# A change to a kernel

A Trainium2 kernel in raw Bass. Each change is traced through the code before it is run; then its result is given, and at the end why.

## The inputs

From the reference program:

~~~python
D_MODEL = 1024
BATCH = 1
SEQ = 256
DEPTH = 2
HEAD_DIM = 64
HEADS_PER_GROUP = 8
DILATION_GROUPS = ((128, 1), (512, 4), (2048, 16))
N_GROUPS = len(DILATION_GROUPS)
ATTN_WIDTH = N_GROUPS * HEADS_PER_GROUP * HEAD_DIM
ATTN_OUT_WIDTH = HEADS_PER_GROUP * HEAD_DIM
CONV_CH = D_MODEL
CONV_WIDTH = 31
D_FF = ((8 * D_MODEL // 3 + 255) // 256) * 256
IN_WIDTH = 3 * ATTN_WIDTH + 2 * CONV_CH + 2 * D_MODEL
ROPE_THETA = 10000.0
Q_BLOCK = 128
EPS = 1e-6
NEG = -1e30
RNN_WIDTH = 1024
RNN_BLOCKS = 16
RNN_CONV = 4
LRU_C = 8.0
NSA_HEADS = 16
NSA_KV_HEADS = 4
GQA_REP = NSA_HEADS // NSA_KV_HEADS
CMP_BLOCK = 32
CMP_STRIDE = 16
CMP_HIDDEN = 128
SLC_BLOCK = 64
SLC_TOPK = 4
WINDOW = 256
Q_CHUNK = 64
FORCE_BONUS = 1.0e4
ROPE_THETA_2 = 500000.0
ROPE_DIM = HEAD_DIM // 4
SC_WIDTH = D_MODEL
SC_CONV = 3
D_FF_2 = 2816
FFN_CONV = 3
NEG_2 = -1e30
AB_SPLITS = (RNN_WIDTH, RNN_WIDTH, NSA_HEADS * HEAD_DIM) + (NSA_KV_HEADS * HEAD_DIM,) * 6 + (3 * NSA_HEADS,)
def setup_inputs(seed=0):
    out = dict(first_inputs(seed))
    for name, value in second_inputs(seed + 1).items():
        if name != "x":
            out[name + "_2"] = value
    return out
def setup_inputs(seed=0):
    import zlib
    import numpy as np
    out = dict(_drawn_inputs(seed))
    spreads = {}
    factors = {'ffn1_norm': 2.679,
     'mix_norm': 3.199,
     'q_norm': 8.0,
     'k_norm': 8.0,
     'conv_ln_g': 2.694,
     'ffn2_norm': 3.201,
     'norm_ffn_post_2': 3.105,
     'lru_b_r_2': 8.0,
     'lru_b_i_2': 8.0,
     'cmp_pe_k_2': 45.493,
     'cmp_pe_v_2': 8.0,
     'sc_conv_b_2': 6.031,
     'ffn_conv_b_2': 3.492}
    for name, (base, spread) in spreads.items():
        noise = np.random.default_rng([zlib.crc32(name.encode()), seed]).standard_normal(out[name].shape)
        drawn = base * np.exp(spread * noise) if base else spread * noise
        out[name] = __import__('jax').numpy.asarray(drawn.astype(out[name].dtype))
    for name, factor in factors.items():
        out[name] = (out[name] * factor).astype(out[name].dtype)
    return out
~~~

## The kernel

This version passes the check below. Parts that the changes do not touch are left out, as marked.

~~~python
import math
from contextlib import ExitStack
import numpy as np
import concourse.bass as bass
from concourse import mybir
ALU = mybir.AluOpType
ACT = mybir.ActivationFunctionType
F32 = mybir.dt.float32
F32R = mybir.dt.float32r
X_AXIS = mybir.AxisListType.X
P = 128
D_MODEL = 1024
SEQ = 256
DEPTH = 2
KT = D_MODEL // P
TT = SEQ // P
D_FF = 2816
FT = D_FF // P
HD = 64
# ... lines 20 to 27 left out
NSA_HEADS = 16
NSA_KV = 4
NSA_REP = NSA_HEADS // NSA_KV
NSA_TILES = NSA_HEADS * HD // P
RNN_TAPS = 4
SHORT_TAPS = 3
CMP_BLOCK = 32
CMP_STRIDE = 16
N_CMP = (SEQ - CMP_BLOCK) // CMP_STRIDE + 1
HALF_BLOCK = CMP_STRIDE // 2
CMP_ROOM = 32
# ... lines 39 to 49 stand in the diff
        self.count, self.now, self.per, self.before = {}, None, {}, {}
    def next(self, sem, k=1):
        self.count[sem.name] = n = self.count.get(sem.name, 0) + k
        return n if self.now is None else self.now * self.per[sem.name] + n
    def last(self, sem):
        return self.count[sem.name]
    def skip(self, sem, k):
        self.count[sem.name] = self.count.get(sem.name, 0) + k
    def turn(self, i, per):
        self.now, self.per = i, {sem.name: k for sem, k in per}
        self.before = {name: self.count.get(name, 0) for name in self.per}
    def turned(self, number):
        for name, k in self.per.items():
            asked = self.count.get(name, 0) - self.before[name]
            assert asked == k, (name, asked, k)
            self.count[name] = self.before[name] + k * number
        self.now = None
def vector_columns():
    at, n = {}, 0
# ... lines 69 to 80 left out
        at[name, 0] = n
# ... lines 82 to 85 left out
for _name, _width in (("mean_all", P), ("one", 1), ("eps", 1),
                      ("identity", P), ("mean_head", P), ("rot", P), ("rot16", P),
                      ("dup0", P), ("dup1", P), ("rotdup0", P), ("rotdup1", P),
# ... lines 89 to 95 stand in the diff
def residue_order():
    return np.arange(SEQ).reshape(SEQ // 4, 2, 2).transpose(1, 0, 2).reshape(-1)
def shape_tables():
    t = {}
    eye = np.eye(P, dtype=np.float64)
    t["identity"] = eye
# ... lines 102 to 113 left out
    for par in range(2):
        pick = np.zeros((2, 1))
        pick[par] = 1.0
# ... lines 117 to 131 left out
    for q in range(TT):
        i = order[q * P:(q + 1) * P][:, None]
        own = order[q * P:(q + 1) * P][None, :]
        blocks = []
        for (window, dil), keys in zip(((128, 1), (512, 4), (2048, 16)), (order[None, :], own, own)):
            ok = ((i - keys) % dil == 0) & (np.abs(i - keys) // dil <= window // (2 * dil))
            blocks.append(np.where(ok, 0.0, NEG))
        t[f"mask{q}"] = np.concatenate(blocks, 1)
        i = q * P + np.arange(P)[:, None]
        t[f"causal{q}"] = np.where(np.arange((q + 1) * P)[None, :] <= i, 0.0, NEG)
        end = np.arange(N_CMP)[None, :] * CMP_STRIDE + CMP_BLOCK - 1
# ... lines 143 to 149 stand in the diff
def build(nc, x_in, weights, vecs_in, tables_in, bv_in, mod_in, out):
    with ExitStack() as ctx:
        def sb(name, *shape, dt=F32):
            return ctx.enter_context(nc.sbuf_tensor(name, [P, *shape], dt))
        def sem(name):
            return ctx.enter_context(nc.semaphore(name))
# ... lines 156 to 165 left out
        tabs = sb("tabs", N_TAB)
        gate_a = sb("gate_a", 2, SEQ)
        hid_hi_all = sb("hid_hi", NSA_KV * (2 * HALF_BLOCK + P), dt=F32R)
        hid_lo_all = sb("hid_lo", NSA_KV * (2 * HALF_BLOCK + P), dt=F32R)
        hid_hi = hid_hi_all[:, 0:2 * SEQ].rearrange("p (a b) -> p a b", a=2)
        hid_lo = hid_lo_all[:, 0:2 * SEQ].rearrange("p (a b) -> p a b", a=2)
# ... lines 172 to 181 stand in the diff
        rsum = sb("rsum", 2 * TT * NSA_HEADS)
        rrec = sb("rrec", 2 * TT * NSA_HEADS)
        ARENA = 20750
        arena = sb("arena", ARENA)
# ... lines 186 to 197 left out
        conv = take(KT, SEQ)
# ... lines 199 to 222 left out
        th = take(KT, SEQ)
        hk = take(NSA_KV * N_CMP)
# ... lines 225 to 231 stand in the diff
        s2 = kcs_row[:, 0:1024].rearrange("p (a b) -> p a b", a=2)
# ... lines 233 to 236 left out
        pt2 = mod_w_row[:, 0:1024].rearrange("p (a b) -> p a b", a=2)
# ... lines 238 to 246 left out
        bank = [ctx.enter_context(nc.psum_tensor(f"bank{i}", [P, 512], F32)) for i in range(8)]
# ... lines 248 to 252 left out
        def tab(name):
            at, width = TABLES[name]
            return tabs[:, at:at + width]
        def vec(name, l, k=0, width=1):
            at = VEC[name, l] + k
            return vecs[:, at:at + width]
        def rows(ap, n):
            return ap[:, None, :].broadcast_to([P, n, ap.shape[-1]])
        def cols(ap, n):
            return ap[:, :, None].broadcast_to([P, ap.shape[1], n])
# ... lines 263 to 273 left out
        hi_ready = sem("weight_high_parts_ready")
        lo_ready = [sem(f"weight_low_part_ready{i}") for i in range(SPLIT)]
# ... lines 276 to 278 left out
        dve_link = sem("dve_result_written")
# ... lines 280 to 289 left out
        gate_ready = sem("activated_gate_ready")
        gate_copied = sem("gate_tile_copied")
        gate_convolved = sem("gate_tile_convolved")
        hid_ready = sem("hidden_tile_ready")
# ... lines 294 to 298 left out
        hm_root = sem("head_root_ready")
# ... lines 300 to 306 stand in the diff
        conv_ready = sem("convolution_ready")
# ... lines 308 to 340 left out
        decay_ready = sem("decay_ready")
# ... lines 342 to 349 stand in the diff
        kcs_ready = sem("doubled_kv_ready")
# ... lines 351 to 381 left out
        def _(sp):
# ... lines 383 to 391 left out
            with sp.Fori(1, whole) as i:
                for n in range(RAW):
                    sp.wait_ge(lo_ready[n % SPLIT], i * (RAW // SPLIT) + (n // SPLIT + 1 - RAW // SPLIT))
                    tile = weights[bass.ds(i * RAW + n, 1)].rearrange("a p w -> (a p) w")
                    sp.dma_start(w_raw[:, n, :], tile).then_inc(w_full[n], 16)
            for n in range(whole * RAW, N_TILES):
                sp.wait_ge(lo_ready[n % SPLIT], (n - RAW) // SPLIT + 1)
# ... lines 399 to 403 left out
        def _(pool):
            for n in range(DEPTH * MOD_PARTS * KT):
                if n >= MOD_BUF:
                    pool.wait_ge(mod_w_used, n - MOD_BUF + 1)
                pool.dma_start(mod_w[:, n % MOD_BUF, :], mod_in[n]).then_inc(mod_w_full[n % MOD_BUF], 16)
        @block.tensor
        def _(pe):
# ... lines 411 to 414 left out
            def mm(o, lhs, rhs, start=True, stop=True, sig=None, share=False):
                ins = pe.matmul(o, lhs, rhs, start=start, stop=stop, skip_group_check=share)
                if sig is not None:
                    ins.then_inc(sig, 1)
                elif state["release"]:
                    ins.then_inc(w_used, 1)
                    state["release"] = False
                return ins
            def slot():
                n = state["tile"] % SPLIT
                pe.wait_ge(lo_ready[n], w.next(lo_ready[n]))
# ... lines 426 to 466 left out
            def column_pair(each=None, frees="pair", order=range(KT), between=None):
                b = pair_bank(frees)
                if each is h_ready:
                    normed_pair(b)
                    return
                column(half(b, 0), each, order=order)
                if between is not None:
                    between()
                column(half(b, 1), sig=pair_full, order=order)
# ... lines 476 to 480 left out
            def ffn(mod=False):
                def down(j, par, last=False):
                    n = slot()
                    pe.wait_ge(hid_ready, w.next(hid_ready))
                    for m in range(KT):
                        product(half(m // 2, m % 2), n, m, hid_hi[:, par, :], hid_lo[:, par, :],
# ... lines 487 to 508 stand in the diff
                mm(o, h_lo[:, kt, tok], w_hi[:, n, at], False, False, share=True)
                mm(o, h_hi[:, kt, tok], w_lo[:, n, at], False, last, sig, share=True)
# ... lines 511 to 530 left out
            def turn(o, src, sig=None):
                ins = pe.transpose(o, src, tab("identity"))
                if sig is not None:
                    ins.then_inc(sig, 1)
            def first_mixer(l):
                if l == 0:
# ... lines 537 to 546 stand in the diff
                    owed[k] = None
# ... lines 548 to 555 left out
                def spread_roots(i):
# ... lines 557 to 559 left out
                    for c in range(2):
                        for qt in range(TT):
                            for par in range(2):
                                at = (c * TT + qt) * 2 + par
                                mm(bank[6][par * HD:(par + 1) * HD, (c * TT + qt) * P:(c * TT + qt + 1) * P],
                                   head_roots[:, i % 2, at:at + 1].broadcast_to([P, HD]), tab("identity"),
                                   sig=spread_full if (c, qt, par) == (1, TT - 1, 1) else None)
                for i in range(QT):
# ... lines 568 to 578 stand in the diff
                        spread_roots(QT - 2)
# ... lines 580 to 589 stand in the diff
                    hd, qt = u // TT, u % TT
# ... lines 591 to 599 left out
                def turns(u):
# ... lines 601 to 624 left out
                column_pair()
                pe.wait_ge(ytm_ready, w.next(ytm_ready))
                for qt in range(TT):
# ... lines 628 to 640 stand in the diff
                    n = slot()
# ... lines 642 to 646 left out
                    if i == 1:
                        pe.wait_ge(csq_ready, w.next(csq_ready))
# ... lines 649 to 692 stand in the diff
                        mm(half(2 * kind + g // 2, g % 2), tab(f"dup{g % 2}"),
                           zk[:, kind, (g // 2) * SEQ:(g // 2 + 1) * SEQ],
                           sig=kdup_full if g == NSA_KV - 1 else None)
                column_pair()
                column_pair()
                def q_rotated(i):
                    if i >= 2:
                        pe.wait_ge(qrot_free, w.next(qrot_free))
                    mm(bank[6 + i % 2][:, :], tab("rot16"), qn[:, 2 * i:2 * i + 2, :].rearrange("p a b -> p (a b)"),
                       sig=qrot_full)
                def k_rotated(kind):
                    for g in range(NSA_KV):
                        src = zk[:, kind, (g // 2) * SEQ:(g // 2 + 1) * SEQ]
                        mm(half(g // 2, g % 2), tab(f"dup{g % 2}"), src)
                        mm(half(2 + g // 2, g % 2), tab(f"rotdup{g % 2}"), src,
                           sig=kr_full if g == NSA_KV - 1 else None)
# ... lines 709 to 760 left out
                for qt in range(TT):
                    for par in range(2):
                        for k in range(NSA_HEADS // 2):
                            hd = 2 * k + par
                            g, p0 = hd // NSA_REP, HD * par
                            mm(bank[par][:, k * CMP_ROOM:k * CMP_ROOM + N_CMP], q_half(qn, hd, qt),
                               kcmp[p0:p0 + HD, g * N_CMP:(g + 1) * N_CMP],
                               sig=cs_full if (par, k) == (1, NSA_HEADS // 2 - 1) else None)
# ... lines 769 to 789 left out
                def turns(u):
# ... lines 791 to 833 left out
            def short_conv_mixer():
                for m in range(KT):
                    column_pair(h_ready if m == 0 else None)
                for i in range(KT // 2):
                    column_pair(None, vc_sum)
                for i in range(KT // 2):
# ... lines 840 to 857 stand in the diff
                mean_squares()
# ... lines 859 to 865 stand in the diff
            w = Count()
# ... lines 867 to 873 stand in the diff
                while state["split"] <= min(upto, N_TILES - 1):
                    n = state["split"]
# ... lines 876 to 878 left out
                    act_f(w_hi[:, n % SPLIT, :], w_raw[:, n % RAW, :], ACT.Copy).then_inc(hi_ready, 1)
# ... lines 880 to 890 left out
            def squares(src, ready):
                for kt in range(KT):
                    if kt % 2 == 0 and ready is not None:
                        act.wait_ge(ready, w.next(ready))
                    act_f(work[:, kt, :], src[:, kt, :], ACT.Square).then_inc(sq_ready, 1)
                act.wait_ge(stat_full, w.next(stat_full))
                act_f(rinv[:, :], half(6, 0), ACT.Sqrt, bias=tab("eps")).then_inc(root_ready, 1)
            def norm(ready, shift):
                squares(x, ready)
                for kt in range(KT):
                    act.wait_ge(scaled, w.next(scaled))
                    act_f(h_hi[:, kt, :], work[:, kt, :], ACT.Identity,
                          bias=shift[:, kt:kt + 1] if shift is not None else 0.0).then_inc(h_high, 1)
# ... lines 904 to 908 left out
            def ffn_steps(step):
                t0 = state["tile"]
                high_parts(t0 + 2)
                with act.Fori(0, FT // 2 - 1) as i:
                    w.turn(i, [(pair_full, 2), (gate_convolved, 2 * (step is conv_step)), (w_used, 6)]
                           + [(s, 16) for s in w_full])
                    for j in range(2):
                        step(j, t0 + 3 * j)
                        high_parts(t0 + 3 * j + 5)
                w.turned(FT // 2 - 1)
                state["split"] += 3 * (FT - 4)
                for j in range(FT - 2, FT):
                    step(j % 2, t0 + 3 * j)
                    high_parts(min(t0 + 3 * j + 5, t0 + 3 * FT + 1))
                state["tile"], state["pair"] = t0 + 3 * FT, state["pair"] + FT
            def plain_step(par, t):
                act.wait_ge(pair_full, w.next(pair_full))
                act_f(gate_a[:, par, :], half(UP + par, 0), ACT.Silu).then_inc(gate_ready, 1)
            def conv_step(par, t):
                act.wait_ge(pair_full, w.next(pair_full))
                act_f(fpad[:, par, SHORT_TAPS - 1:], half(UP + par, 0), ACT.Copy).then_inc(gate_copied, 1)
                high_parts(t + 3)
                act.wait_ge(gate_convolved, w.next(gate_convolved))
                act_f(gate_a[:, par, :], gate_a[:, par, :], ACT.Silu).then_inc(gate_ready, 1)
            def heads(count, maxima, per, exponentials, turned, n_turned, beside):
                for u in range(count + 1):
# ... lines 935 to 937 left out
                    if u >= 1:
                        act.wait_ge(pt_full, w.next(pt_full))
                        n = n_turned(u - 1)
                        act_f(turned[:, (u - 1) % 2, 0:n], bank[2 + (u - 1) % 2][:, 0:n], ACT.Copy).then_inc(pt_ready, 1)
                    beside(u)
            def first_mixer(l):
# ... lines 944 to 946 left out
                for m in range(KT):
                    b, _ = next_pair()
                    act_f(gate_a[:, m % 2, :], half(b, 1), ACT.Sigmoid,
                          bias=vec("b_in", l, KT + m)).then_inc(gate_ready, 1)
                    high_parts(state["tile"] + 2)
                def head_root(i):
                    act.wait_ge(hm_full, w.next(hm_full))
                    act_f(head_roots[:, i % 2, :], bank[2][:, 4 * TT * (i % 2):4 * TT * (i % 2 + 1)], ACT.Sqrt,
                          bias=tab("eps")).then_inc(hm_root, 1)
# ... lines 956 to 1033 left out
            def recurrent_nsa_mixer():
# ... lines 1035 to 1107 left out
                for kind, o, ready in ((0, hk, hk_ready), (1, hv, hv_ready)):
                    at = kind * SEQ + NSA_KV
                    src = bank[3][:, at:at + NSA_KV * N_CMP].rearrange("p (n g) -> p g n", g=NSA_KV)
# ... lines 1111 to 1149 left out
            def short_conv_mixer():
                for m in range(KT):
                    b, _ = next_pair()
                    act_f(gate_a[:, m % 2, :], half(b, 0), ACT.Copy).then_inc(gate_copied, 1)
# ... lines 1154 to 1177 left out
            for l in range(DEPTH):
                act.wait_ge(mod_ready, w.next(mod_ready, MOD_PARTS))
# ... lines 1180 to 1183 left out
                ffn_steps(conv_step)
                squares(y, y_down)
# ... lines 1186 to 1192 stand in the diff
                v.scalar_tensor_tensor(tiny[:, 0, :], lam, -1.0, lam, ALU.mult, ALU.max).then_inc(lam_ready, 1)
                v.tensor_scalar(tiny[:, 5, :], lam, -1.0, 0.0, ALU.mult, ALU.max).then_inc(dve_link, 1)
# ... lines 1195 to 1216 left out
                v.memset(fpad[:, :, 0:SHORT_TAPS - 1], 0.0).then_inc(dve_link, 1)
                dve.wait_ge(dve_link, w.next(dve_link))
            def low_parts(upto):
                while state["split"] <= min(upto, N_TILES - 1):
                    n = state["split"]
                    dve.wait_ge(hi_ready, w.next(hi_ready))
                    v.tensor_tensor(w_lo[:, n % SPLIT, :], w_raw[:, n % RAW, :],
                                    w_hi[:, n % SPLIT, :].bitcast(F32), ALU.subtract
                                    ).then_inc(lo_ready[n % SPLIT], 1)
                    state["split"] += 1
# ... lines 1227 to 1284 left out
            def hidden(par):
                g, b = gate_a[:, par, :], UP + par
                dve.wait_ge(gate_ready, w.next(gate_ready))
                v.tensor_tensor(hid_hi[:, par, :], g, half(b, 1), ALU.mult)
                v.tensor_tensor(g, g, half(b, 1), ALU.mult).then_inc(dve_link, 1)
                dve.wait_ge(dve_link, w.next(dve_link))
                v.tensor_tensor(hid_lo[:, par, :], g, hid_hi[:, par, :].bitcast(F32), ALU.subtract
                                ).then_inc(hid_ready, 1)
            def gate_conv(par, j, at_w, at_b):
                dve.wait_ge(gate_copied, w.next(gate_copied))
                g = gate_a[:, par, :]
                for k in range(SHORT_TAPS):
                    src = fpad[:, par, k:k + SEQ]
                    tap = vecs[:, bass.ds(j * SHORT_TAPS + (at_w + k), 1)]
                    if k == 0:
                        ins = v.tensor_scalar(g, src, tap, vecs[:, bass.ds(j + at_b, 1)], ALU.mult, ALU.add)
                    else:
                        ins = v.scalar_tensor_tensor(g, src, tap, g, ALU.mult, ALU.add)
                    if k < SHORT_TAPS - 1:
# ... lines 1304 to 1335 stand in the diff
                for b in range(4):
                    dve.wait_ge(down_full, w.next(down_full))
                    if l is None:
                        v.scalar_tensor_tensor(x[:, 2 * b:2 * b + 2, :], two(bank[b][:, :]), 0.5,
                                               x[:, 2 * b:2 * b + 2, :], ALU.mult, ALU.add).then_inc(x_ready, 1)
                    else:
                        v.tensor_copy(y[:, 2 * b:2 * b + 2, :], two(bank[b][:, :])).then_inc(y_down, 1)
# ... lines 1343 to 1361 left out
            def first_mixer(l):
# ... lines 1363 to 1372 left out
                for m in range(KT):
                    b, free = next_pair(wait=False)
                    dve.wait_ge(gate_ready, w.next(gate_ready))
                    tokens = upad[:, m, CONV_PAD:CONV_PAD + SEQ].rearrange("p (a h l) -> p h a l", h=2, l=2)
                    for r in range(2):
                        at = slice(r * P, (r + 1) * P)
                        ins = v.scalar_tensor_tensor(
                            tokens[:, r], half(b, 0)[:, at].rearrange("p (a l) -> p a l", l=2), vec("b_in", l, m),
                            gate_a[:, m % 2, at].rearrange("p (a l) -> p a l", l=2), ALU.add, ALU.mult)
                    ins.then_inc(free, 1)
# ... lines 1383 to 1391 stand in the diff
                def q_or_k(i):
                    gain, g = "q" if i < QT // 2 else "k", (2 * i % QT) // GT
                    z, t2, root = z_buf[:, i % 2, :], sq_buf[:, i % 2, :], head_roots[:, i % 2, :]
# ... lines 1395 to 1398 left out
                    low_parts(state["tile"] + 2)
                    dve.wait_ge(rot_full, w.next(rot_full))
                    v.scalar_tensor_tensor(two(t2), two(bank[7][:, :]), vec(gain + "_gain_swapped", l, g),
                                           rows(tab("sin"), 2), ALU.mult, ALU.mult).then_inc(rot_free, 1)
# ... lines 1403 to 1412 stand in the diff
                w.skip(pair_full, QT)
                state["pair"] += QT
                advance()
                for i in range(QT):
# ... lines 1417 to 1426 stand in the diff
                    v.tensor_tensor(vt[:, :, i * SEQ:(i + 1) * SEQ], two(bank[b][:, :]),
                                    rows(v_bias[:, i * SEQ:(i + 1) * SEQ], TT), ALU.add).then_inc(free, 1)
                    some_taps(TAPS_V - TAPS_V // 2)
                    low_parts(state["tile"] + 2)
# ... lines 1431 to 1439 stand in the diff
                    v.tensor_tensor_reduce(scores_s[:, u % 2, :], bank[u % 2][:, :], tab(f"mask{qt}"), -SCALE, -4.0 * NEG,
# ... lines 1441 to 1476 left out
                for i in range(KT // 2):
# ... lines 1478 to 1480 left out
                    if i == 1:
# ... lines 1482 to 1485 left out
                        for kt in list(range(GT, KT)) + list(range(GT)):
                            v.tensor_tensor(conv[:, kt, :], conv[:, kt, :], rinv[:, :], ALU.mult).then_inc(cnorm, 1)
                        for kt in range(GT, KT):
# ... lines 1489 to 1495 stand in the diff
                    for c in range(2):
                        m = 2 * i + c
                        ins = v.scalar_tensor_tensor(t[:, c * SEQ:(c + 1) * SEQ], half(b, c), vec("b_conv_proj", l, m),
# ... lines 1499 to 1501 left out
                    v.memset(tiny[:, 7, :], 0.0).then_inc(dve_link, 1)
# ... lines 1503 to 1525 stand in the diff
                    v.scalar_tensor_tensor(o, o, 1.0, vec(name, l, 0, KT), ALU.add, ALU.mult).then_inc(mod_ready, 1)
            def recurrent_nsa_mixer():
                skip_pairs(2)
                v.memset(xpad[:, :, 0:RNN_TAPS - 1], 0.0)
                v.memset(kcs[HD:P, :, :, SEQ - 1:SEQ], 0.0)
# ... lines 1531 to 1538 stand in the diff
                    dve.wait_ge(kdup_full, w.next(kdup_full))
                    for b in range(2):
                        src = two(bank[2 * kind + b][:, :])
                        v.tensor_copy(kcs[0:HD, kind, 2 * b:2 * b + 2, :], src[0:HD])
                        ins = v.tensor_copy(kcs[HD:P, kind, 2 * b:2 * b + 2, 0:SEQ - 1], src[HD:P, :, 1:SEQ])
# ... lines 1544 to 1548 left out
                def rotate_q(i):
                    dve.wait_ge(qrot_full, w.next(qrot_full))
                    t = two(rtmp[:, i % 2, :])
                    v.tensor_tensor(t, two(bank[6 + i % 2][:, :]), rows(tab("sin16"), 2), ALU.mult).then_inc(qrot_free, 1)
# ... lines 1553 to 1572 left out
                def rotate_k(kind):
                    dve.wait_ge(kr_full, w.next(kr_full))
                    for b in range(2):
# ... lines 1576 to 1578 left out
                        v.tensor_tensor(o, two(bank[b][:, :]), rows(tab("cos16"), 2), ALU.mult).then_inc(dve_link, 1)
# ... lines 1580 to 1638 left out
                for g in range(NSA_KV):
                    src = bank[6][:, HD + g * HD:HD + (g + 1) * HD]
                    ins = v.tensor_tensor(v4[:, g], rows(src, NSA_REP), cols(tab("own_rep"), HD), ALU.mult)
                ins.then_inc(cmp_ready, 1)
                for qt in range(TT):
                    dve.wait_ge(cs_full, w.next(cs_full))
                    by_parity = scc.rearrange("p (h par) n -> p par h n", par=2)
                    for par in range(2):
                        src = bank[par][:, 0:NSA_HEADS // 2 * CMP_ROOM].rearrange(
# ... lines 1648 to 1664 left out
                    v.scalar_tensor_tensor(rc, rc, tab(f"seen{qt}"), gate, ALU.mult, ALU.mult).then_inc(dve_link, 1)
# ... lines 1666 to 1674 left out
                def add_branches(lot):
                    qt, g = lot // NSA_KV, lot % NSA_KV
                    k0, n = 2 * NSA_REP * lot, 2 * NSA_REP
                    dve.wait_ge(o_full, w.next(o_full, NSA_REP))
# ... lines 1679 to 1684 left out
                    v.tensor_tensor(otmp.rearrange("p (k d) -> p k d", d=HD),
                                    bank[6 + lot % 2][:, :].rearrange("p (k d) -> p k d", d=HD),
                                    cols(rrec[:, k0:k0 + n], HD), ALU.mult).then_inc(o_free, 1)
# ... lines 1688 to 1730 left out
                for i in range(KT // 2):
                    b, _ = next_pair()
# ... lines 1733 to 1735 left out
            def short_conv_mixer():
                v.memset(vpad[:, :, 0:SHORT_TAPS - 1], 0.0)
                for m in range(KT):
                    b, free = next_pair(wait=False)
                    dve.wait_ge(gate_copied, w.next(gate_copied))
# ... lines 1741 to 1745 left out
                for i in range(KT // 2):
                    b, _ = next_pair()
# ... lines 1748 to 1752 left out
                for i in range(KT // 2):
                    b, _ = next_pair()
# ... lines 1755 to 1757 left out
            for l in range(DEPTH):
                norm(vec("ffn1_norm", l, 0, KT))
# ... lines 1760 to 1770 stand in the diff
                if l == 0:
# ... lines 1772 to 1784 left out
def weight_tiles(a):
# ... lines 1786 to 1788 left out
    def ffn(gate, up, down):
        g, u = block_tiles(gate), block_tiles(up)
        d = down.reshape(FT, P, TILE)
        add(g[0]), add(u[0])
        for j in range(1, FT):
            add(g[j]), add(u[j]), add(d[j - 1])
        add(d[FT - 1])
# ... lines 1796 to 1912 left out
~~~

## The check

Each version is built for the chip and then run in the instruction-level simulator with its race detector on. The run must end, and the outputs must be finite and agree with the reference within bounds. A version can fail by a data race, a semaphore race, a deadlock, NaN or inf, wrong values, a read of memory that it has not written, or a refusal by the build. The simulator fills memory that was never written with NaN and refuses most reads of bytes that still belong to an earlier tile.

## Change 1, to the kernel above

~~~diff
--- before.py
+++ after.py
@@ -39,11 +39,12 @@
 SCALE = 1.0 / math.sqrt(HD)
 MOD_PARTS = 6
 RAW = 6
-MOD_BUF = 3
+MOD_BUF = 2
 SPLIT = 3
 TILE = KT * P
 TAPS_GLU, TAPS_QK, TAPS_V, TAPS_HEADS = 8, 6, 6, 6
 UNIT_GATES = 12
+MOD_TURNS = (3, 4, 3)
 RNN_UNITS = (10, 12, 14, 16, 18, 20, 22, 24)
 class Count:
     def __init__(self):
@@ -89,7 +90,7 @@
                       ("cos", SEQ), ("sin", SEQ), ("cos16", SEQ), ("sin16", SEQ),
                       ("mask0", 4 * P), ("mask1", 4 * P), ("causal0", P), ("causal1", 2 * P),
                       ("cmp0", N_CMP), ("cmp1", N_CMP), ("seen0", 1), ("seen1", 1),
-                      ("own_rep", NSA_REP), ("pick", 4)):
+                      ("own_rep", NSA_REP)):
     TABLES[_name] = (N_TAB, _width)
     N_TAB += _width
 NORM_TAB = P + 2
@@ -143,7 +144,6 @@
         t[f"cmp{q}"] = np.where(end <= i, 0.0, NEG)
         t[f"seen{q}"] = (i >= CMP_BLOCK - 1).astype(np.float64)
     t["own_rep"] = np.kron(np.eye(NSA_REP), np.ones((CMP_ROOM, 1)))
-    t["pick"] = np.eye(P)[:, ::P // 4]
     t["one"] = np.ones((P, 1))
     t["eps"] = np.full((P, 1), EPS)
     return np.concatenate([t[n] for n in TABLES], 1).astype(np.float32)
@@ -172,10 +172,10 @@
         op_hi = hid_hi_all[:, :].rearrange("p (g n) -> p g n", g=NSA_KV)
         op_lo = hid_lo_all[:, :].rearrange("p (g n) -> p g n", g=NSA_KV)
         fpad = sb("fpad", 2, SHORT_TAPS - 1 + SEQ)
-        mod_w = sb("mod_w_buf", MOD_BUF, TILE)
+        mod_room = sb("mod_w_buf", MOD_BUF + 2, TILE)
+        mod_w, mod_sum = mod_room[:, 0:MOD_BUF], mod_room[:, MOD_BUF:]
         modv = sb("modv", DEPTH, MOD_PARTS, KT)
-        c_act = sb("c_act", KT, P // 4)
-        mod_rows = sb("mod_rows", 2 * P)
+        c_act = sb("c_act", KT)
         decay = sb("decay", KT)
         tiny = sb("tiny", 8, KT)
         nmax = sb("nmax", 2 * TT * NSA_HEADS)
@@ -225,7 +225,7 @@
         hv = take(NSA_KV * N_CMP)
         hb = take(2)
         kcs_row = kcs.rearrange("p a b c -> p (a b c)")
-        mod_w_row = mod_w[:, :, :].rearrange("p a b -> p (a b)")
+        mod_w_row = mod_room[:, :, :].rearrange("p a b -> p (a b)")
         kcmp = zk[:, 0, 0:NSA_KV * N_CMP]
         hrep = kcs_row[:, 0:512].rearrange("p (a b c) -> p a b c", a=NSA_KV, b=NSA_REP)
         v4 = kcs_row[:, 512:1536].rearrange("p (a b c) -> p a b c", a=NSA_KV, b=NSA_REP)
@@ -300,7 +300,6 @@
         head_recip = sem("head_reciprocal_root_ready")
         spread_full = sem("head_roots_spread_in_psum")
         rot_full = sem("rotated_in_psum")
-        z_turned = sem("rotary_sum_ready")
         rot_free = sem("rotation_bank_free")
         qk_ready = sem("q_or_k_pair_ready")
         conv_link = sem("conv_tap_added")
@@ -342,8 +341,6 @@
         c_ready = sem("c_activated")
         mod_w_full = [sem(f"mod_weight_full{i}") for i in range(MOD_BUF)]
         mod_w_used = sem("mod_weight_used")
-        mod_row_full = sem("mod_rows_in_psum")
-        mod_row_taken = sem("mod_rows_taken")
         mod_col_full = sem("mod_columns_in_psum")
         mod_ready = sem("mod_vectors_ready")
         kdup_full = sem("doubled_kv_in_psum")
@@ -487,22 +484,20 @@
                                 j == 0 and m % 2 == 0, last, down_full if last and m % 2 else None, share=True)
                     slot_done()
                 column_pair(h_ready, None)
-                if mod:
-                    mod_tiles(2)
                 column_pair(None, None)
-                if mod:
-                    mod_tiles(2)
                 down(0, 0)
                 t0, p0 = state["tile"], state["pair"]
-                with pe.Fori(0, (FT - 2) // 2) as i:
-                    w.turn(i, [(s, 2) for s in lo_ready] + [(hid_ready, 2)])
-                    for s in range(2):
-                        column_pair(None, None)
-                        down(1, (1 + s) % 2)
-                w.turned((FT - 2) // 2)
+                turns = MOD_TURNS if mod else (sum(MOD_TURNS),)
+                for k, number in enumerate(turns):
+                    with pe.Fori(0, number) as i:
+                        w.turn(i, [(s, 2) for s in lo_ready] + [(hid_ready, 2)])
+                        for s in range(2):
+                            column_pair(None, None)
+                            down(1, (1 + s) % 2)
+                    w.turned(number)
+                    if k < len(turns) - 1:
+                        mod_cols()
                 state["tile"], state["pair"] = t0 + 3 * (FT - 2), p0 + FT - 2
-                if mod:
-                    mod_cols()
                 down(FT - 1, (FT - 1) % 2, last=True)
             def token_product(o, tok, kt, n, at, first, last, sig=None):
                 mm(o, h_hi[:, kt, tok], w_hi[:, n, at], first, False, share=True)
@@ -537,10 +532,6 @@
                     pe.wait_ge(tabs_loaded, w.next(tabs_loaded, 16))
                 for m in range(KT):
                     column_pair(h_ready if m == 0 else None)
-                    if m < 4:
-                        mod_tiles(1)
-                    if m == 5:
-                        mod_cols()
                 def qk_stats(i):
                     k = i % 2
                     pe.wait_ge(owed[k], w.next(owed[k]))
@@ -568,11 +559,6 @@
                     column_pair(between=(lambda: spread_roots(i - 2)) if i >= 2 else None)
                     if i >= 1:
                         qk_stats(i - 1)
-                    if i < KT:
-                        mod_tiles(1, 3)
-                    if i == KT + 1:
-                        mod_cols(3)
-                mod_tiles(2, 3)
                 for i in range(QT // 2):
                     token_pair()
                     if i == 0:
@@ -580,10 +566,6 @@
                         qk_stats(QT - 1)
                     if i == 1:
                         spread_roots(QT - 1)
-                    if i < 5:
-                        mod_tiles(2 if i == 0 else 1, 3)
-                    else:
-                        mod_cols(3)
                 pe.wait_ge(qk_ready, w.next(qk_ready))
                 w.skip(rot_free, 1)
                 def scores(u):
@@ -628,13 +610,11 @@
                     for b in range(GT):
                         turn(bank[2 + qt][:, b * P:(b + 1) * P], y_tm[:, qt, b * P:(b + 1) * P],
                              yt_full if (qt, b) == (TT - 1, GT - 1) else None)
-                mod_tiles(2)
                 column_pair()
                 pe.wait_ge(conv_ready, w.next(conv_ready))
                 for kt in range(KT):
                     mm(half(6, 0), tab("mean_all"), conv[:, kt, :], kt == 0, kt == KT - 1,
                        cmean_full if kt == KT - 1 else None)
-                mod_tiles(2)
                 pe.wait_ge(ya_ready, w.next(ya_ready))
                 for i in range(KT // 2):
                     b = pair_bank()
@@ -649,44 +629,22 @@
                         for kt in range(KT):
                             mm(half(6, 1), tab("mean_all"), work[:, kt, :], kt == 0, kt == KT - 1,
                                cvar_full if kt == KT - 1 else None)
-                        mod_tiles(2)
-                mod_tiles(2)
                 column_pair(csplit, order=list(range(GT, KT)) + list(range(GT)))
-                mod_cols()
                 for i in range(1, KT // 2):
                     column_pair(order=list(range(GT, KT)) + list(range(GT)))
                 for i in range(KT // 2):
                     column_pair(gmix_ready if i == 0 else None, res_pair)
-            def mod_tiles(count, b=7):
-                for _ in range(count):
-                    n = state["mod"]
-                    part, kt = divmod(n, KT)
-                    state["mod"] += 1
-                    if n == 0:
-                        pe.wait_ge(c_ready, w.next(c_ready))
-                    if kt == 0 and part:
-                        pe.wait_ge(mod_ready, w.next(mod_ready))
-                    pe.wait_ge(mod_w_full[n % MOD_BUF], w.next(mod_w_full[n % MOD_BUF], 16))
-                    blocks = mod_w[:, n % MOD_BUF, :].rearrange("p (h j c) -> p j h c", h=2, j=4)
-                    for j in range(4):
-                        rows = slice(j * P // 4, (j + 1) * P // 4)
-                        mm(bank[b][rows, 0:2 * P].rearrange("p (h c) -> p h c", h=2), c_act[:, kt, :], blocks[:, j],
-                           kt == 0, kt == KT - 1, mod_w_used if j == 3 else None)
-                    if kt == KT - 1:
-                        pe.wait_ge(mod_w_used, n + 1)
-                        pe.sem_inc(mod_row_full, 1)
-            def mod_cols(b=7):
-                pe.wait_ge(mod_row_taken, w.next(mod_row_taken))
-                for h in range(2):
-                    mm(bank[b][:, 2 * P + 4 * h:2 * P + 4 * h + 4], mod_rows[:, h * P:(h + 1) * P], tab("pick"),
-                       sig=mod_col_full if h else None)
+            def mod_cols():
+                part = state["mod"]
+                state["mod"] += 1
+                pe.wait_ge(mod_w_used, KT * (part + 1))
+                for m in range(KT):
+                    mm(bank[7][:, m:m + 1], mod_sum[:, part % 2, m * P:(m + 1) * P], tab("one"),
+                       sig=mod_col_full if m == KT - 1 else None)
             def recurrent_nsa_mixer():
                 column_pair(h_ready)
-                mod_tiles(2)
                 column_pair()
-                mod_tiles(2)
                 column_pair()
-                mod_cols()
                 column_pair()
                 for kind in range(2):
                     for g in range(NSA_KV):
@@ -840,18 +798,14 @@
                     column_pair(bgv_ready if i == 0 else None, y_pair)
             for l in range(DEPTH):
                 mean_squares()
-                ffn(l > 0)
-                mod_tiles(2)
+                ffn(True)
                 mean_squares()
-                mod_tiles(2)
+                mod_cols()
                 first_mixer(l)
-                mod_tiles(2)
                 mean_squares()
-                mod_tiles(2)
                 ffn(True)
-                mod_tiles(2)
                 mean_squares()
-                mod_tiles(2)
+                mod_cols()
             for l in range(DEPTH):
                 mean_squares()
                 recurrent_nsa_mixer() if l == 0 else short_conv_mixer()
@@ -859,7 +813,7 @@
                 mean_squares()
                 ffn()
                 mean_squares()
-            assert state["mod"] == DEPTH * MOD_PARTS * KT
+            assert state["mod"] == DEPTH * MOD_PARTS
             assert state["tile"] == N_TILES, (state["tile"], N_TILES)
         @block.scalar
         def _(act):
@@ -867,7 +821,7 @@
             state = {"pair": 0, "tile": 0, "split": 0}
             act_f = nc.scalar.activation
             def first_vectors():
-                act_f(c_act[:, :, :], cols(vec("c", 0, 0, KT), P // 4), ACT.Silu).then_inc(c_ready, 1)
+                act_f(c_act[:, :], vec("c", 0, 0, KT), ACT.Silu).then_inc(c_ready, 1)
                 act.wait_ge(lam_ready, w.next(lam_ready))
                 act_f(tiny[:, 1, :], tiny[:, 0, :], ACT.Exp, scale=-1.0).then_inc(lam_exp, 1)
             def high_parts(upto):
@@ -1186,7 +1140,7 @@
         @block.vector
         def _(dve):
             w = Count()
-            state = {"pair": 0, "conv": 0, "tile": 0, "split": 0, "part": 0}
+            state = {"pair": 0, "conv": 0, "tile": 0, "split": 0, "part": 0, "mod": 0}
             v = nc.vector
             def first_vectors():
                 lam = vec("lam", 0, 0, KT)
@@ -1304,32 +1258,35 @@
                         ins.then_inc(dve_link, 1)
                         dve.wait_ge(dve_link, w.next(dve_link))
                 ins.then_inc(gate_convolved, 1)
-            def ffn_steps(l=None, mod=False):
+            def ffn_steps(l=None):
                 assert state["pair"] % 2 == 0
                 t0 = state["tile"]
-                links = 2 if l is None else 2 * SHORT_TAPS
+                links = 2 * SHORT_TAPS
                 at = None if l is None else (VEC["ffn_conv_w", l], VEC["ffn_conv_b", l])
                 low_parts(t0 + 2)
-                with dve.Fori(0, FT // 2 - 1) as i:
-                    w.turn(i, [(gate_ready, 2), (dve_link, links), (hi_ready, 6), (gate_copied, 2 * (l is not None))])
-                    for j in range(2):
-                        if at:
+                if at:
+                    with dve.Fori(0, FT // 2 - 1) as i:
+                        w.turn(i, [(gate_ready, 2), (dve_link, links), (hi_ready, 6), (gate_copied, 2)])
+                        for j in range(2):
                             gate_conv(j, i * 2 + j, *at)
                             low_parts(t0 + 3 * j + 3)
-                        hidden(j)
-                        low_parts(t0 + 3 * j + 5)
-                w.turned(FT // 2 - 1)
-                if mod:
-                    mod_copy()
-                state["split"] += 3 * (FT - 4)
-                for j in range(FT - 2, FT):
-                    if at:
+                            hidden(j)
+                            low_parts(t0 + 3 * j + 5)
+                    w.turned(FT // 2 - 1)
+                    state["split"] += 3 * (FT - 4)
+                    for j in range(FT - 2, FT):
                         gate_conv(j % 2, j, *at)
                         low_parts(t0 + 3 * j + 3)
-                    hidden(j % 2)
-                    low_parts(min(t0 + 3 * j + 5, t0 + 3 * FT + 1))
-                if mod:
-                    mod_vector()
+                        hidden(j % 2)
+                        low_parts(min(t0 + 3 * j + 5, t0 + 3 * FT + 1))
+                else:
+                    for j in range(FT):
+                        hidden(j % 2)
+                        low_parts(min(t0 + 3 * j + 3, t0 + 3 * FT + 1))
+                        mod_tiles(2 if j < 2 else 1)
+                        low_parts(min(t0 + 3 * j + 5, t0 + 3 * FT + 1))
+                        if j - 2 in (2 * MOD_TURNS[0], 2 * sum(MOD_TURNS[:2])):
+                            mod_vector()
                 state["tile"] = t0 + 3 * FT
                 w.skip(pair_full, FT)
                 state["pair"] += FT
@@ -1383,9 +1340,7 @@
                     if m >= 2:
                         some_taps(TAPS_GLU - TAPS_GLU // 2)
                     low_parts(state["tile"] + 2)
-                    if m == 4:
-                        mod_copy()
-                    if m == 6:
+                    if m == 2:
                         mod_vector()
                     if m >= 2:
                         some_taps(TAPS_GLU // 2)
@@ -1403,10 +1358,10 @@
                     v.scalar_tensor_tensor(two(z), two(z), vec(gain + "_gain", l, g), rows(tab("cos"), 2),
                                            ALU.mult, ALU.mult).then_inc(dve_link, 1)
                     dve.wait_ge(dve_link, w.next(dve_link))
-                    v.tensor_tensor(z, z, t2, ALU.add).then_inc(z_turned, 1)
+                    v.tensor_tensor(z, z, t2, ALU.add).then_inc(dve_link, 1)
                 def scale_heads(i):
                     dst, t0 = (qf if i < QT // 2 else kf), 2 * i % QT
-                    dve.wait_ge(z_turned, w.next(z_turned))
+                    dve.wait_ge(dve_link, w.next(dve_link))
                     dve.wait_ge(spread_full, w.next(spread_full))
                     v.tensor_tensor(dst[:, t0:t0 + 2, :], two(bank[6][:, :]), two(z_buf[:, i % 2, :]), ALU.mult
                                     ).then_inc(qk_ready, 1)
@@ -1417,10 +1372,6 @@
                     advance()
                     q_or_k(i)
                     some_taps(TAPS_QK)
-                    if i == KT - 1:
-                        mod_copy(3)
-                    if i == KT + 1:
-                        mod_vector(3)
                 dve.wait_ge(v_bias_full, w.next(v_bias_full, 16))
                 for i in range(QT // 2):
                     b, free = next_pair(2 if i else 0)
@@ -1431,9 +1382,6 @@
                     some_taps(TAPS_V // 2)
                     if i == 1:
                         scale_heads(QT - 1)
-                    if i == 4:
-                        mod_copy(3)
-                mod_vector(3)
                 for u in range(units):
                     dve.wait_ge(sc_full, w.next(sc_full))
                     qt = u % TT
@@ -1489,7 +1437,6 @@
                             conv_low(kt, True)
                 for kt in range(GT):
                     conv_low(kt, kt % 2 == 0)
-                mod_copy()
                 for i in range(KT // 2):
                     b, free = next_pair()
                     t = sq_buf[:, i % 2, :]
@@ -1503,23 +1450,34 @@
                     dve.wait_ge(dve_link, w.next(dve_link))
                     v.tensor_tensor(gmix[:, 2 * i:2 * i + 2, :], gmix[:, 2 * i:2 * i + 2, :], two(t), ALU.add
                                     ).then_inc(gmix_sum, 1)
-                    if i == 0:
-                        mod_vector()
                 split_low(gmix, gmix_ready)
                 for i in range(KT // 2):
                     b, _ = next_pair()
                     v.tensor_tensor(x[:, 2 * i:2 * i + 2, :], two(bank[b][:, :]), x[:, 2 * i:2 * i + 2, :], ALU.add
                                     ).then_inc(res_pair, 1)
-            def mod_copy(b=7):
-                dve.wait_ge(mod_row_full, w.next(mod_row_full))
-                v.tensor_copy(mod_rows[:, :], bank[b][:, 0:2 * P]).then_inc(mod_row_taken, 1)
-            def mod_vector(b=7):
+            def mod_tiles(count):
+                for _ in range(count):
+                    n = state["mod"]
+                    state["mod"] += 1
+                    part, kt = divmod(n, KT)
+                    if n == 0:
+                        dve.wait_ge(c_ready, w.next(c_ready))
+                    else:
+                        dve.wait_ge(mod_w_used, n)
+                    dve.wait_ge(mod_w_full[n % MOD_BUF], w.next(mod_w_full[n % MOD_BUF], 16))
+                    o, src, c = mod_sum[:, part % 2, :], mod_w[:, n % MOD_BUF, :], c_act[:, kt:kt + 1]
+                    if kt == 0:
+                        ins = v.tensor_scalar(o, src, c, None, ALU.mult)
+                    else:
+                        ins = v.scalar_tensor_tensor(o, src, c, o, ALU.mult, ALU.add)
+                    ins.then_inc(mod_w_used, 1)
+            def mod_vector():
                 l, part = divmod(state["part"], MOD_PARTS)
                 state["part"] += 1
                 name = {1: "mix_pre", 2: "mix_post", 4: "ffn_pre", 5: "ffn_post"}.get(part)
                 o = modv[:, l, part, :]
                 dve.wait_ge(mod_col_full, w.next(mod_col_full))
-                v.tensor_tensor(o, bank[b][:, 2 * P:2 * P + KT], vec("mod_b", l, part * KT, KT), ALU.add
+                v.tensor_tensor(o, bank[7][:, 0:KT], vec("mod_b", l, part * KT, KT), ALU.add
                                 ).then_inc(dve_link if name else mod_ready, 1)
                 if name:
                     dve.wait_ge(dve_link, w.next(dve_link))
@@ -1531,8 +1489,6 @@
                 def xr_pair(i):
                     b, free = next_pair()
                     v.tensor_copy(xpad[:, 2 * i:2 * i + 2, RNN_TAPS - 1:], two(bank[b][:, :])).then_inc(free, 1)
-                mod_copy()
-                mod_vector()
                 xr_pair(0)
                 xr_pair(1)
                 for kind in range(2):
@@ -1760,11 +1716,12 @@
                 if l == 0:
                     low_parts(2)
                     first_vectors()
-                ffn_steps(None, l > 0)
+                ffn_steps()
                 first_mixer(l)
                 norm(vec("ffn2_norm", l, 0, KT))
-                ffn_steps(None, True)
+                ffn_steps()
                 final_norm(l)
+                mod_vector()
             for l in range(DEPTH):
                 dve.wait_ge(mod_ready, w.next(mod_ready, MOD_PARTS))
                 norm(modv[:, l, 1, :], modv[:, l, 0, :])
~~~

### Trace

1. The diff, hunk by hunk.
 - Constants: `MOD_BUF` goes from 3 to 2 and `MOD_TURNS = (3, 4, 3)` is new.
 - Tables: the `pick` name and its data go.
 - SBUF: `mod_room` has 4 rows of `TILE`, viewed as `mod_w` and `mod_sum`. `c_act` shrinks to KT columns and `mod_rows` goes. `mod_w_row` now views `mod_room`.
 - Semaphores `z_turned`, `mod_row_full` and `mod_row_taken` go.
 - PE `ffn`: one `Fori` of 10 becomes three of 3, 4 and 3 when `mod`, with `mod_cols()` between them. All `mod_tiles` calls go.
 - PE `mod_cols`: eight matmuls into `bank[7][:, 0:8]`.
 - ACT: `c_act` is written without replication.
 - DVE `ffn_steps`: the plain branch is unrolled, with `mod_tiles` and `mod_vector` inside. `mod_vector` also moves to `m == 2` and to after `final_norm`.
 - DVE: `scale_heads` waits on `dve_link`.

2. Counts of the modulation work. FT is 22. The DVE does `mod_tiles(2)` at j=0 and 1, then one tile for j=2..21, which is 24 tiles per FFN. Four FFNs give 96 = 2·6·8, the count that the Pool loop loads. PE calls `mod_cols` twice in each FFN and once after `mean_squares`: 12, as the assert asks. The DVE calls `mod_vector` at j=8 and j=16 (`j - 2 in (6, 14)`) and once outside each FFN: 12. The counts agree.

3. Are the values still right? Old column 4h+j took block h·512+j·128 of the tile. New column m takes `mod_sum[:, part % 2, m * P:(m + 1) * P]`, the same block. The DVE sums over kt with `c_act[:, kt:kt + 1]`, and the matmul with `tab("one")` sums over partitions. `one` sits at column P, inside `NORM_TAB = P + 2`, whose name and size point to the early load that `mean_all` uses too. The load itself is left out.

4. Ordering of `mod_sum` and `mod_w`. Tile n waits `mod_w_used >= n`, so its read of `o` follows the completed write of tile n-1. Only the DVE increments this semaphore. Pool loads tile n after `mod_w_used >= n - 1`, when tile n-2, the owner of the slot, is done. Part 2 reuses `mod_sum` row 0 from tile 16, at j=14. By then `mod_vector` at j=8 has waited for `mod_col_full`, so PE has read part 0. All three orders are closed by waits.

5. Bank 7: can PE write it while the DVE still reads it? The part 1 `mod_cols` waits for 16, reached at j=13, and VectorE, a strict FIFO in the Trainium skill's PSUM page, has passed the j=8 read. The part 2 `mod_cols` waits for 24, after j=16. Part 3 waits for 32, after `m == 2`. No collision arises.

6. Can the waits for modulation alone lock up? PE reaches the first `mod_cols` after down 6. It needs count 8, and the DVE count after step j is j+3 tiles... for j≥1 that is 4 at j=1 and 8 at j=5. The second `mod_cols` comes after down 14 and needs 16, reached at j=13. `mod_vector` at j=8 follows `hidden(8)`, whose pair PE issues after `mod_cols`. These waits resolve.

7. `dve_link` in place of `z_turned`. The sum in `q_or_k(i)` increments it, and `scale_heads(i)` waits. The count works if `scale_heads(i-1)` stands before the cosine product of `q_or_k(i)`. Lines 1395-1398 are left out, but PE issues `spread_roots(i - 2)` before `qk_stats(i - 1)`, and `scale_heads(QT - 1)` stands at V step 1, which fits that place. No `mod_vector` remains between. No fault is shown.

8. Space. `mod_room` adds 4096 B. `c_act` gives back 992, `mod_rows` 1024 and `pick` 16, so growth is 2064 B. The total cannot be formed. The later users of `mod_w_row` that are printed come after all parts are finished.

9. What do the new matmuls between the loops do to the release of weight slots? `mm` reads: `if sig is not None: ins.then_inc(sig, 1)`, `elif state["release"]: ins.then_inc(w_used, 1)`, then `state["release"] = False`. `down` calls `slot_done()` after its last product, so the flag can only be paid by the next matmul without `sig`. The body of `slot_done` is left out, but `release` has no other evident purpose. It is Python state, fixed when the body is traced.

10. Loop 1 is traced after `down(0, 0)`, with the flag True. Its first matmul carries a `w_used` increment, and the body uses 6 slots (two pairs of two tiles and two downs). It emits 6 increments and ends with the flag True. Entry equals exit, so every trip gives 6. The old single loop had this shape.

11. Now `mod_cols()` runs. Its m=0 matmul has `sig=None` and the flag is True, so it takes the increment and sets the flag False. The next seven change nothing. Loop 2 is traced with the flag False, so its first matmul has no increment. The body emits 5 increments and ends with the flag True. Trip 0 is right, since `mod_cols` paid the old debt. At the start of trip 1 the last down of trip 0 is owed, yet the emitted first matmul pays nothing. The same holds at trips 2 and 3. Four trips give 20 increments, and the second `mod_cols` gives 1: 21 for 24 slots. Loop 3 loses 2 more.

12. Does ACT notice? `ffn_steps` on ACT counts `(w_used, 6)` per trip and overwrites `w_hi` slot `n % SPLIT` with SPLIT=3, so tile n needs the release of tile n-3. With one increment missing it needs tile n-2 released, and with three missing it needs tile n itself. The third is missing at trip 3 of loop 2: ACT waits for the use of a tile that it has not produced, while PE waits on `lo_ready` for that tile and the DVE on `hi_ready`. No later increment exists to free them. This can bind sooner, at the first or second missing one, because a pair needs both of its tiles.

13. Could something else absorb the loss? Count's asserts on PE cover `lo_ready` and `hid_ready`, not `w_used`, so the build does not stop it. `ffn(True)` is now called from l=0, so the first FFN already meets this.

14. Weighing. Data order, bank 7 and values hold. The lost `w_used` increments occur on every schedule in the first FFN. One unseen link is `slot_done`. The forecast is a deadlock among PE, ACT and DVE in the second loop of the first FFN.

Verdict before the run: it deadlocks (chance of passing: 12 in 100).

### Result

The version deadlocked.

~~~text
DeadlockException: Deadlock detected!
simulate(): machine quiescent with 42 timeline(s) still parked — deadlock:
  core 0 I-12465: parked on SemWait { wait: SyncWait { sync_type: semaphore, id: 113, ant_name: Some("weight_tiles_used"), wait_mode: sem_ge_reg, wait_value: None, wait_reg: Some("Activation_tmp_12462") }, receive_overhead_ns: 8 }
  core 0 I-15114: parked on SemWait { wait: SyncWait { sync_type: semaphore, id: 109, ant_name: Some("weight_high_parts_ready"), wait_mode: sem_ge_imm, wait_value: Some(37), wait_reg: None }, receive_overhead_ns: 7 }
  core 0 I-161: parked on SemWait { wait: SyncWait { sync_type: semaphore, id: 182, ant_name: Some("mod_weight_used"), wait_mode: sem_ge_imm, wait_value: Some(14), wait_reg: None }, receive_overhead_ns: 8 }
  core 0 I-19608: parked on SemWait { wait: SyncWait { sync_type: semaphore, id: 110, ant_name: Some("weight_low_part_ready0"), wait_mode: sem_ge_reg, wait_value: None, wait_reg: Some("SP_tmp_69") }, receive_overhead_ns: 0 }
  core 0 I-696: parked on SemWait { wait: SyncWait { sync_type: semaphore, id: 110, ant_name: Some("weight_low_part_ready0"), wait_mode: sem_ge_reg, wait_value: None, wait_reg: Some("PE_tmp_693") }, receive_overhead_ns: 29 }
[cut]
~~~

## Trying a fix

Steps 10 and 11 found it: `mod_cols()` clears `state["release"]` before loop 2 is traced. `weight_high_parts_ready` at 37 is tile 36, which likely needs 34 increments of `weight_tiles_used`. Trip 1 lost one and trip 2 another, leaving 33. The cut message hides ACT's number. The flag must survive `mod_cols`.

~~~diff
--- before.py
+++ after.py
@@ -639,7 +639,9 @@
                 state["mod"] += 1
                 pe.wait_ge(mod_w_used, KT * (part + 1))
+                owed_release, state["release"] = state["release"], False
                 for m in range(KT):
                     mm(bank[7][:, m:m + 1], mod_sum[:, part % 2, m * P:(m + 1) * P], tab("one"),
                        sig=mod_col_full if m == KT - 1 else None)
+                state["release"] = owed_release
             def recurrent_nsa_mixer():
                 column_pair(h_ready)
~~~

Every loop is now traced with the flag True on entry and on exit, so each trip pays 6 increments, and the debt of the down before `mod_cols` is paid by the next pair's first matmul, as inside a loop. The DVE reaches counts 8 and 16 at j=5 and j=13 without that payment. The calls after `mean_squares` meet a False flag. The risk left is a later fault in the mixer, such as the `dve_link` order in left-out lines; it seems small. Chance of passing: 85 in 100.

The patched version passed the check.

The run confirms that the lost releases alone stopped the program; it was not run on a chip. The patch cures the fault and keeps the change whole. It gives up the release at `mod_cols`' first matmul, which now comes at the next pair's first matmul, after that pair's wait on `lo_ready`. That `mean_squares` leaves the flag False is a guess at left-out lines, but restoring the flag is right either way. No other printed place needs mending.

## Why change 1 failed

The flag is Python state read while a `Fori` body is traced, so every trip of the loop repeats what its value at entry decided. A body whose first matmul must pay the previous trip's last slot has to be entered with the flag as the body leaves it. This rule comes from the code. The earlier kernel had one loop directly after `down(0, 0)`, so the flag was True at entry and at exit. The waits are unsatisfiable in the program itself, so a chip would hang too (not run there).

The trace in hindsight. Steps 9 to 11 decided it. Step 12 is false in its main count: "The third is missing at trip 3 of loop 2" as the binding loss. Two lost increments suffice, at the starts of trips 1 and 2, for tiles 28 and 34, and the next payment would need PE to start tile 36. Trip 3 is never reached. The same step's hedge, "at the first or second missing one", contains the right case, but its reason, "because a pair needs both of its tiles", is wrong: with two increments missing, ACT needs the release of tile n-1, and that release is attached to PE's first matmul on tile n. Step 9 rested on the left-out body of `slot_done`; the message together with the patched version's pass bears it out. Step 7's placement of `scale_heads` rested on left-out lines, and the patched version passes with it unchanged.

To carry over. When a runtime loop is split and instructions are put between the parts, compare every Python flag that decides an emitted increment at the loop's entry with its value at the body's end. Where they differ, count increments per trip against what the waiting engine assumes.
